# A change to a kernel

A Trainium2 kernel in Tile. Each change is traced through the code before it is run; then its result is given, and at the end why.

## The inputs

From the reference program:

~~~python
D_MODEL = 1024
BATCH = 1
SEQ = 1024
DEPTH = 2
CHUNK = 64
RMS_EPS = 1e-6
M_HEADS = 4
M_HEAD_DIM = D_MODEL // 4
M_WIDTH = M_HEADS * M_HEAD_DIM
CONV_K = 4
P_GROUPS = 4
P_WINDOWS = (2, 4, 8, 16)
P_GROUP_DIM = D_MODEL // 4
P_WIDTH = P_GROUPS * P_GROUP_DIM
A_IN = 3 * M_WIDTH + 2 * M_HEADS + 2 * P_WIDTH
A_OUT_IN = M_WIDTH + P_WIDTH
C_HEADS = 8
QK_NOPE = 128
QK_ROPE = 64
QK_HEAD = QK_NOPE + QK_ROPE
V_HEAD = 128
Q_LORA = 384
KV_LORA = 256
C_WIDTH = C_HEADS * V_HEAD
C_IN = Q_LORA + KV_LORA + QK_ROPE + C_WIDTH
ROPE_THETA = 10000.0
Q_BLOCK = 128
N_A = (DEPTH + 1) // 2
N_C = DEPTH // 2
kernel_name = 'hybrid_mlstm_pool_mla_stream'
_drawn_inputs = setup_inputs
def setup_inputs(seed: int = 0) -> dict:
    key = jax.random.key(seed)
    ks = list(jax.random.split(key, 32))
    f32 = jnp.float32
    def normal(shape, scale):
        return jax.random.normal(ks.pop(), shape, f32) * scale
    def gain(shape):
        return 1.0 + normal(shape, 0.02)
    x = normal((BATCH, SEQ, D_MODEL), 1.0)
    offsets = jax.random.randint(ks.pop(), (BATCH, 1), 0, 64) * CHUNK
    positions = (offsets + jnp.arange(SEQ)[None, :]).astype(jnp.int32)
    a_b_if = jnp.concatenate([normal((N_A, M_HEADS), 0.1),
                              jnp.linspace(3.0, 6.0, M_HEADS)[None, :] + normal((N_A, M_HEADS), 0.1)], axis=-1)
    return {
        'x': x,
        'positions': positions,
        'a_norm_g': gain((N_A, D_MODEL)),
        'a_w_in': normal((N_A, D_MODEL, A_IN), D_MODEL ** -0.5),
        'a_b_if': a_b_if,
        'a_conv_w': normal((N_A, CONV_K, M_WIDTH), CONV_K ** -0.5),
        'a_conv_b': normal((N_A, M_WIDTH), 0.02),
        'a_w_q': normal((N_A, M_HEADS, M_HEAD_DIM, M_HEAD_DIM), M_HEAD_DIM ** -0.5),
        'a_w_k': normal((N_A, M_HEADS, M_HEAD_DIM, M_HEAD_DIM), M_HEAD_DIM ** -0.5),
        'a_w_v': normal((N_A, M_HEADS, M_HEAD_DIM, M_HEAD_DIM), M_HEAD_DIM ** -0.5),
        'a_head_norm_g': gain((N_A, M_WIDTH)),
        'a_skip': gain((N_A, M_WIDTH)),
        'a_pool_w': normal((N_A, P_GROUPS, P_GROUP_DIM, P_GROUP_DIM), P_GROUP_DIM ** -0.5),
        'a_pool_scale': 1.0 + normal((N_A, P_WIDTH), 0.1),
        'a_w_out': normal((N_A, A_OUT_IN, D_MODEL), A_OUT_IN ** -0.5),
        'c_norm_g': gain((N_C, D_MODEL)),
        'c_w_in': normal((N_C, D_MODEL, C_IN), D_MODEL ** -0.5),
        'c_q_norm_g': gain((N_C, Q_LORA)),
        'c_kv_norm_g': gain((N_C, KV_LORA)),
        'c_w_uq': normal((N_C, Q_LORA, C_HEADS * QK_HEAD), Q_LORA ** -0.5),
        'c_w_ukv': normal((N_C, KV_LORA, C_HEADS * (QK_NOPE + V_HEAD)), KV_LORA ** -0.5),
        'c_qn_g': gain((N_C, QK_HEAD)),
        'c_kn_g': gain((N_C, QK_HEAD)),
        'c_w_out': normal((N_C, C_WIDTH, D_MODEL), C_WIDTH ** -0.5),
    }
def setup_inputs(seed=0):
    import zlib
    import numpy as np
    out = dict(_drawn_inputs(seed))
    spreads = {}
    factors = {'a_norm_g': 3.109,
     'a_conv_b': 4.9,
     'a_head_norm_g': 8.0,
     'a_skip': 8.0,
     'c_norm_g': 8.0,
     'c_q_norm_g': 8.0,
     'c_kv_norm_g': 8.0,
     'c_qn_g': 8.0,
     'c_kn_g': 8.0}
    for name, (base, spread) in spreads.items():
        noise = np.random.default_rng([zlib.crc32(name.encode()), seed]).standard_normal(out[name].shape)
        drawn = base * np.exp(spread * noise) if base else spread * noise
        out[name] = __import__('jax').numpy.asarray(drawn.astype(out[name].dtype))
    for name, factor in factors.items():
        out[name] = (out[name] * factor).astype(out[name].dtype)
    return out
~~~

## The kernel

This version passes the check below. Parts that the changes do not touch are left out, as marked.

~~~python
import numpy as np
from contextlib import ExitStack
import concourse.bacc as bacc
import concourse.bass as bass
import concourse.tile as tile
from concourse import mybir
from concourse.bass_utils import run_bass_kernel_spmd
from concourse.masks import make_identity
F32 = mybir.dt.float32
F32R = mybir.dt.float32r
I32 = mybir.dt.int32
AF = mybir.ActivationFunctionType
ALU = mybir.AluOpType
PSUM = bass.MemoryType.PSUM
DRAM = bass.MemoryType.DRAM
AX = mybir.AxisListType
P = 128
S = 1024
D = 1024
NT = S // P
KD = D // P
HALF = 512
EPS = 1e-6
M_HEADS = 4
HD = 256
# ... lines 26 to 28 left out
ROPE = 64
QKH = NOPE + ROPE
QL = 384
KVL = 256
QL_T = QL // P
KVL_T = KVL // P
A_XM, A_OM, A_GATE, A_ZM, A_XP, A_ZP = 0, 1024, 2048, 2056, 3080, 4104
C_CQ, C_CKV, C_KPE, C_Z = 0, QL, QL + KVL, QL + KVL + ROPE
# ... lines 37 to 41 left out
OUT_AHEAD = 3
PAD = 15
TRI = (0, 512, 896, 1152, 1280)
# ... lines 45 to 52 left out
    for _ in range(n):
# ... lines 54 to 64 left out
def hybrid(tc, ins, consts, out, dbg=None):
    nc = tc.nc
    ctx = ExitStack()
    with ctx:
        _hybrid(ctx, tc, nc, ins, consts, out, dbg)
def _hybrid(ctx, tc, nc, ins, consts, out, dbg):
    V, A, G, T, SY = nc.vector, nc.scalar, nc.gpsimd, nc.tensor, nc.sync
    x_in = ins["x"][0]
    out_d = out[0]
    def pool(name, bufs=1, **kw):
        return tc.tile_pool(name=name, bufs=bufs, reuse_waits="tile", **kw)
    cp = ctx.enter_context(tc.tile_pool(name="const", bufs=1))
    dp = ctx.enter_context(tc.tile_pool(name="dram", bufs=1, space=DRAM))
    pmm = ctx.enter_context(tc.tile_pool(name="pmm", bufs=5, space=PSUM))
    ptr = ctx.enter_context(tc.tile_pool(name="ptr", bufs=3, space=PSUM))
    y_d = dp.tile([2 * D, S], F32, name="y_d")
# ... lines 81 to 92 stand in the diff
    def add_rows(name, ap, n):
        nonlocal at
        pieces.append((at, n, ap))
        col[name] = at
        at += n
    add_rows("conv_w", ins["a_conv_w"][0].rearrange("c (k p) -> (c k) p", p=P), 32)
    add_rows("conv_b", ins["a_conv_b"].rearrange("o (k p) -> (o k) p", p=P), 8)
    add_rows("head_g", ins["a_head_norm_g"].rearrange("o (k p) -> (o k) p", p=P), 8)
    add_rows("skip", ins["a_skip"].rearrange("o (k p) -> (o k) p", p=P), 8)
    add_rows("pool_s", ins["a_pool_scale"].rearrange("o (k p) -> (o k) p", p=P), 8)
    add_rows("c_norm_g", ins["c_norm_g"].rearrange("o (k p) -> (o k) p", p=P), 8)
    add_rows("q_norm_g", ins["c_q_norm_g"].rearrange("o (k p) -> (o k) p", p=P), QL_T)
    add_rows("kv_norm_g", ins["c_kv_norm_g"].rearrange("o (k p) -> (o k) p", p=P), KVL_T)
    add_rows("qn_g", ins["c_qn_g"][:, 0:NOPE], 1)
# ... lines 107 to 119 left out
    def split(hi, lo, src, hi_eng="pool"):
        if hi_eng == "pool":
            i = G.tensor_scalar(hi, src, 1.0, 1.0, ALU.mult, ALU.mult)
        elif hi_eng == "act":
            i = A.copy(hi, src)
        else:
            i = V.tensor_copy(hi, src)
        return i, V.tensor_tensor(lo, src, hi.bitcast(F32), ALU.subtract)
    def split_scaled(hi, lo, src, scale):
        A.activation(hi, src, AF.Copy if isinstance(scale, float) else AF.Identity, scale=scale)
        V.scalar_tensor_tensor(lo, src, scale, hi.bitcast(F32), ALU.mult, ALU.subtract)
    def split_psum(hi, lo, src):
        A.copy(hi, src)
        V.tensor_tensor(lo, src, hi.bitcast(F32), ALU.subtract)
    def mm3(acc, terms, start=True, stop=True):
        n = len(terms)
        for i, ((lh, ll), (rh, rl)) in enumerate(terms):
            T.matmul(acc, lh, rh, start=start and i == 0, stop=False)
            T.matmul(acc, lh, rl, start=False, stop=False)
            T.matmul(acc, ll, rh, start=False, stop=stop and i == n - 1)
    wpool = {}
    def wload(shape, src, hi_eng="pool", own=None, into=None):
        n = int(np.prod(shape[1:]))
        queue = wpool.get("queue", SY)
        wp, WN, nst, nsp = wpool["now"] if own is None else own
        sp_, nst = wpool.get("stage", (wp, nst)) if own is None else (wp, nst)
        st = sp_.tile([P, WN], F32, name="w_st", tag="w_st", bufs=nst)
        if into is not None:
            flat = "p k n -> p (k n)"
            queue.dma_start(st[:, :n].rearrange("p (k n) -> p k n", n=shape[2]), src)
            split(into[0][:].rearrange(flat), into[1][:].rearrange(flat), st[:, :n], hi_eng)
            return into
        hi = wp.tile([P, WN], F32R, name="w_hi", tag="w_hi", bufs=nsp)
        lo = wp.tile([P, WN], F32R, name="w_lo", tag="w_lo", bufs=nsp)
        if len(shape) == 3:
            sv = st[:, :n].rearrange("p (k n) -> p k n", n=shape[2])
            hv = hi[:, :n].rearrange("p (k n) -> p k n", n=shape[2])
            lv = lo[:, :n].rearrange("p (k n) -> p k n", n=shape[2])
        else:
            sv, hv, lv = st[:, :n], hi[:, :n], lo[:, :n]
        queue.dma_start(sv, src)
        insts = split(hi[:, :n], lo[:, :n], st[:, :n], hi_eng)
        if wpool.pop("behind", None):
            for i in insts:
                tc.keep_in_program_order(i)
        return hv, lv
    def rstd_of(dst, ssq, n):
        V.tensor_scalar(dst, ssq, 1.0 / n, EPS, ALU.mult, ALU.add)
        shape = list(dst.shape)
        G.tensor_tensor(dst, dst, mhalf[:shape[0], 0:1].to_broadcast(shape), ALU.pow)
    mhalf = cp.tile([P, 1], F32, name="mhalf")
    V.memset(mhalf[:], -0.5)
    w_in = ins["a_w_in"][0]
    wctx = ExitStack()
    wpool["now"] = (wctx.enter_context(pool("weights")), 4 * (HD + 8), 2, 3)
# ... lines 175 to 182 stand in the diff
    bs = hp.tile([P, NT, 4], F32, name="bs", bufs=1)
    wst = hp.tile([P, 4, 4], F32, name="wst", bufs=1)
    wint = hp.tile([P, 4, 4], F32, name="wint", bufs=1)
    pcorr = hp.tile([P, 4, 16], F32, name="pcorr", bufs=1)
    vones = hp.tile([P, 2], F32, name="vones", bufs=1)
    vzero = hp.tile([P, 2], F32, name="vzero", bufs=1)
    def om_weights(h, parts=(0, 1)):
        width = HD + (8 if h == M_HEADS - 1 else 0)
        c0 = A_OM + h * HD
        res = []
        for kk in parts:
            wh, wl = wload([P, 4, width], w_in[kk * 512:(kk + 1) * 512, c0:c0 + width].rearrange("(k p) n -> p k n", p=P))
            res += [(wh[:, k, :], wl[:, k, :]) for k in range(4)]
# ... lines 196 to 204 stand in the diff
    def new_sig():
        sig = hp.tile([P, NT, HD], F32, name="sig", tag="sig", bufs=1)
# ... lines 207 to 217 stand in the diff
            A.activation(sq[:], xts[j][:], AF.Square, accum_out=rs[:])
            rstd_of(rs[:], rs[:], D)
            return rs
        def x_scale(j, rs):
            V.scalar_tensor_tensor(xts[j][:], xts[j][:], rs[:], gbc[:], ALU.mult, ALU.mult)
# ... lines 223 to 232 stand in the diff
        V.memset(vones[:, 0:1], 1.0)
# ... lines 234 to 265 stand in the diff
        for _ in range(n):
            if next(gen, gen) is gen:
                return
    def y_store(row0, half, src):
        SY.dma_start(y_d[row0:row0 + P, half * HALF:(half + 1) * HALF], src)
    def xm_pieces(h, xm, ws=(None, None)):
        for f in range(2):
            x0 = xm[f]
            V.memset(x0[:, PAD - 3:PAD], 0.0)
            def use(half, ps):
# ... lines 276 to 285 stand in the diff
            A.activation(acc, xm[f][:, t0 + PAD:t0 + PAD + HALF], AF.Identity,
                         bias=gcol("conv_b", ft), scale=gcol("conv_w", 3 * 8 + ft))
            for tap in range(3):
                V.scalar_tensor_tensor(acc, xm[f][:, t0 + PAD - 3 + tap:t0 + PAD - 3 + tap + HALF], gcol("conv_w", tap * 8 + ft),
# ... lines 290 to 351 stand in the diff
            return t[0:p, at:at + n]
        def small(n=NT):
            return area(0, n * 4).rearrange("p (n h) -> p n h", h=4)
        a1, a2, a3, lf = small(), small(), small(), small()
        V.scalar_tensor_tensor(a1[:], f_v, -1.0, f_v, ALU.mult, ALU.max)
        A.activation(a1[:], a1[:], AF.Exp, scale=-1.0)
        V.tensor_scalar(a2[:], a1[:], 1.0, None, ALU.add)
        A.activation(a3[:], a2[:], AF.Ln)
        V.scalar_tensor_tensor(a1[:], a2[:], -1.0, a1[:], ALU.add, ALU.subtract)
        V.reciprocal(a2[:], a2[:])
        V.tensor_tensor(a1[:], a1[:], a2[:], ALU.mult)
        V.tensor_tensor(a3[:], a3[:], a1[:], ALU.subtract)
        V.scalar_tensor_tensor(lf[:], f_v, 0.0, a3[:], ALU.min, ALU.subtract)
# ... lines 365 to 370 left out
        ps = ptr.tile([P, 512], F32, name="g_ps", tag="tr")
# ... lines 372 to 410 left out
        for i in range(NT):
# ... lines 412 to 415 left out
            dst = rr[:, :, c, TRI[ii] // P:TRI[ii + 1] // P].rearrange("p h j -> p j h")
            V.tensor_tensor(dst, a1[:, 0:n, :], r[:, i:i + n, :], ALU.add)
        pq = ptr.tile([P, 512], F32, name="g_pq", tag="tr")
        T.transpose(pq[0:80, 0:P], rr[:].rearrange("p h c n -> p (h c n)"), ident[:])
        rrow = area(1, P, 80)
        V.tensor_copy(rrow[:], pq[0:80, 0:P])
        SY.dma_start(rr_d[:].rearrange("h c (n p) -> (h c n) p", p=P), rrow[:])
        for i in range(4):
            V.tensor_tensor(a1[:, i, :], base[:, 4, :], base[:, i, :], ALU.subtract)
            V.tensor_tensor(a2[:, i, :], base[:, 4 + i, :], base[:, 4, :], ALU.subtract)
        V.tensor_tensor(a1[:, 0:4, :], a1[:, 0:4, :], bs[:, 0:4, :], ALU.add)
        mb = carry[:, 4, :].unsqueeze(1).broadcast_to([P, 4, 4])
        V.tensor_tensor(a1[:, 0:4, :], a1[:, 0:4, :], mb, ALU.subtract)
        A.activation(wst[:], a1[:, 0:4, :], AF.Exp)
# ... lines 430 to 456 stand in the diff
            vl = hb.tile([P, 4, HD + 2], F32R, name="vl", tag="vl", bufs=1)
            V.tensor_copy(vh[:, :, HD:HD + 2], vones[:].unsqueeze(1).broadcast_to([P, 4, 2]))
            V.tensor_copy(vl[:, :, HD:HD + 2], vzero[:].unsqueeze(1).broadcast_to([P, 4, 2]))
            self.vh, self.vl = vh, vl
            for jj in range(2):
                ps = pmm.tile([P, 512], F32, name="v_ps", tag="mm")
                for j2 in range(2):
                    js = slice((2 * jj + j2) * P, (2 * jj + j2 + 1) * P)
                    mm3(ps[:, j2 * HD:(j2 + 1) * HD],
                        [((xh[:, k, js], xl[:, k, js]), (wv[0][:, k, :], wv[1][:, k, :])) for k in range(2)])
                pv = ps[:].rearrange("p (j d) -> p j d", d=HD)
                split_psum(vh[:, 2 * jj:2 * jj + 2, 0:HD], vl[:, 2 * jj:2 * jj + 2, 0:HD], pv)
                yield
        def q(self, ws):
# ... lines 471 to 473 left out
            for f in range(2):
                fs = slice(f * P, (f + 1) * P)
# ... lines 476 to 478 left out
        def decay(self):
            h, c, rb = self.h, self.c, self.rb
            for i in range(4):
                tr = slice(TRI[i], TRI[i + 1])
# ... lines 483 to 485 left out
        def scores(self):
            rb, kh, kl, qh, ql = self.rb, self.kh, self.kl, self.qh, self.ql
            self.sh = sh = hb.tile([P, TRI[4]], F32R, name="sh", tag="sh", bufs=1)
            self.sl = sl_ = hb.tile([P, TRI[4]], F32R, name="sl", tag="sl", bufs=1)
            for i in range(4):
                n = HALF - i * P
                ks = slice(i * P, (i + 1) * P)
                tr = slice(TRI[i], TRI[i + 1])
# ... lines 494 to 497 left out
        def update(self):
            h, xc, vh, vl = self.h, self.xc, self.vh, self.vl
# ... lines 500 to 511 left out
            for i in range(4):
                for f, acc in enumerate((acc0, acc1)):
                    fs = slice(f * P, (f + 1) * P)
# ... lines 515 to 518 left out
        def outputs(self, sig):
            h, c, sh, sl_, vh, vl, qh, ql = self.h, self.c, self.sh, self.sl, self.vh, self.vl, self.qh, self.ql
            self.hs = hs = hb.tile([P, 4, HD], F32, name="hs", tag="hs", bufs=1)
            ssq = hb.tile([P, 4], F32, name="h_ssq", tag="h_ssq", bufs=2)
            for j in range(4):
# ... lines 524 to 526 left out
                for i in range(j + 1):
                    o = TRI[i] + (j - i) * P
                    terms.append(((sh[:, o:o + P], sl_[:, o:o + P]), (vh[:, i, :], vl[:, i, :])))
                mm3(ps[:, 0:HD + 2], terms)
                num = ps
                if self.state is not None:
                    sth, stl = self.state
                    pi = ptr.tile([P, 512], F32, name="i_ps", tag="tr")
                    js = slice(j * P, (j + 1) * P)
                    mm3(pi[:, 0:HD + 2], [((qh[:, k, js], ql[:, k, js]), (sth[:, k, :], stl[:, k, :])) for k in range(2)])
                    num = hb.tile([P, HD + 2], F32, name="num", tag="num", bufs=1)
                    A.activation(num[:], pi[:, 0:HD + 2], AF.Copy, scale=wint[:, j, h:h + 1])
                    V.tensor_tensor(num[:], ps[:, 0:HD + 2], num[:], ALU.add)
                den = num[:, HD:HD + 1]
                dn = hb.tile([P, 1], F32, name="dn", tag="dn", bufs=4)
                V.scalar_tensor_tensor(dn[:], den, -1.0, emt[:, tj, h:h + 1], ALU.mult, ALU.max)
# ... lines 543 to 550 stand in the diff
            rstd_of(rs[:], ssq[:], HD)
            for j in range(4):
                V.tensor_scalar(hs[:, j, :], hs[:, j, :], rs[:, j:j + 1], None, ALU.mult)
        def turn(self, xc):
            h, hs = self.h, self.hs
            for f in range(2):
                pt = ptr.tile([P, 512], F32, name="hT_ps", tag="tr")
                for j in range(4):
                    T.transpose(pt[:, j * P:(j + 1) * P], hs[:, j, f * P:(f + 1) * P], ident[:])
                V.scalar_tensor_tensor(xc[:, f, :], pt[:], gcol("head_g", 2 * h + f), xc[:, f, :], ALU.mult, ALU.add)
    def skip_scale(h, xc):
        for f in range(2):
            A.activation(xc[:, f, :], xc[:, f, :], AF.Copy, scale=gcol("skip", 2 * h + f))
    def head_w(name, h):
        return wload([P, 2, HD], ins[name][0, h].rearrange("(k p) n -> p k n", p=P))
    def qk_weights(h, res):
        wt = []
        for name in ("a_w_q", "a_w_k"):
            wp, WN, nst, nsp = wpool["now"]
            st = wp.tile([P, WN], F32, name="w_st", tag="w_st", bufs=nst)
            sv = st[:, 0:2 * HD].rearrange("p (k n) -> p k n", n=HD)
            SY.dma_start(sv, ins[name][0, h].rearrange("(k p) n -> p k n", p=P))
            hi = wp.tile([P, WN], F32R, name="w_hi", tag="w_hi", bufs=nsp)
            lo = wp.tile([P, WN], F32R, name="w_lo", tag="w_lo", bufs=nsp)
            ps = ptr.tile([P, 512], F32, name="wT_ps", tag="tr")
            for d in range(2):
                for k in range(2):
                    T.transpose(ps[:, d * HD + k * P:d * HD + (k + 1) * P], sv[:, k, d * P:(d + 1) * P], ident[:])
            split_psum(hi[:, 0:2 * HD], lo[:, 0:2 * HD], ps[:])
            wt.append([t[:, 0:2 * HD].rearrange("p (k n) -> p k n", n=HD) for t in (hi, lo)])
        yield
        (qh, ql), (kh, kl) = wt
        ah = hb.tile([P, 2, HD], F32R, name="ah", tag="ah", bufs=1)
        al = hb.tile([P, 2, HD], F32R, name="al", tag="al", bufs=1)
        ps = pmm.tile([P, 512], F32, name="a_ps", tag="mm")
        for f in range(2):
            fs = slice(f * P, (f + 1) * P)
            mm3(ps[:, f * HD:(f + 1) * HD], [((qh[:, d, fs], ql[:, d, fs]), (kh[:, d, :], kl[:, d, :])) for d in range(2)])
# ... lines 589 to 636 stand in the diff
        c1.split_c(xc1)
        run(c1.v(x_1, wv))
# ... lines 639 to 670 stand in the diff
        kp = order[4 * (inner - 1) + c]
        return y_d[kp * 256:(kp + 1) * 256, (2 - row) * HALF:(3 - row) * HALF].rearrange("(k p) t -> p k t", p=P)
    def w_src(inner, colb, c):
        kp = order[4 * (inner - 1) + c]
        return w_out[kp * 256:(kp + 1) * 256, (colb - 1) * HALF:colb * HALF].rearrange("(k p) n -> p k n", p=P)
    def fetch(pl, tag, bufs, src, n=2 * HALF):
        st = pl.tile([P, n], F32, name="o_" + tag, tag=tag, bufs=bufs)
        tc.keep_in_program_order(SY.dma_start(st[:, 0:2 * HALF].rearrange("p (k n) -> p k n", n=HALF), src))
        return st[:, 0:2 * HALF]
    def pair(t):
        return t.rearrange("p (k n) -> p k n", n=HALF)
    def operand(pl, tags, bufs, src, n=2 * HALF):
        hi = pl.tile([P, n], F32R, name=tags[0], tag=tags[0], bufs=bufs)
        lo = pl.tile([P, n], F32R, name=tags[1], tag=tags[1], bufs=bufs)
# ... lines 685 to 688 left out
    def b_op(src):
        wp, WN, nst, nsp = wpool["now"]
        return operand(wp, ("w_hi", "w_lo"), nsp, src, WN)
    def early(src):
        wp, WN, nst, nsp = wpool["now"]
        return fetch(wp, "w_st", nst, src, WN)
    L, R = slice(0, HALF), slice(HALF, D)
    def banks(n):
        kinds = [(pmm, "mm")] * 4 if n % 2 == 0 else [(pmm, "mm")] + [(ptr, "tr")] * 3
        return [bank.tile([P, 512], F32, name="o_ps", tag=tag) for bank, tag in kinds]
    def chunk_mm(pss, ao, bo, c, js=range(4)):
        for j in js:
            sl = slice(j * P, (j + 1) * P)
            mm3(pss[j][:], [((ao[0][:, k, sl], ao[1][:, k, sl]), (bo[0][:, k, :], bo[1][:, k, :])) for k in range(2)],
# ... lines 703 to 719 stand in the diff
    tctx = ExitStack()
    tp_ = tctx.enter_context(pool("sums_b"))
    x1t = [op.tile([P, D], F32, name="x1t", tag="x1t", bufs=8) for _ in range(NT)]
    S1, S2, T1, T2 = {}, {}, {}, {}
    ST, TMP = 6, 3
    def stage(src):
        return fetch(sp, "st", ST, src)
    def tmp():
        return sp.tile([P, 2 * HALF], F32, name="o_tmp", tag="tmp", bufs=4)[:]
# ... lines 729 to 742 left out
    def sums(n, c):
        if (n, c) in ops:
            return
        if n == 1:
            a_, b_ = raw[n, c] = tmp(), tmp()
# ... lines 748 to 758 left out
        elif n == 4:
            a_, w21 = raw[n, c]
# ... lines 761 to 766 left out
    def evict(n, j, ps):
        r1, r2 = x1t[4 + j], x1t[j]
        if n == 0:
            A.copy(r1[:, L], ps)
        elif n == 1:
            A.copy(r2[:, L], ps)
        elif n == 2:
            A.copy(r2[:, R], ps)
        elif n == 3:
            tt(r1[:, R], ps, r1[:, L], ALU.add)
            tt(r2[:, L], r1[:, R], r2[:, L], ALU.add)
            tt(r1[:, R], r1[:, R], r2[:, R], ALU.add)
            tt(r2[:, R], r2[:, L], r2[:, R], ALU.add)
            G.dma_start(r2[:], x_in[j * P:(j + 1) * P, :], accum_op=ALU.add)
        elif n == 4:
            tt(r2[:, L], r2[:, L], ps, ALU.subtract)
            G.dma_start(r1[:], x_in[(4 + j) * P:(5 + j) * P, :], accum_op=ALU.add)
        elif n == 5:
            tt(r1[:, L], ps, r1[:, L], ALU.add)
        else:
            tt(r1[:, R], ps, r1[:, R], ALU.add)
    def norm_stats(tp, srcs):
        ssq = tp.tile([P, 4], F32, name="nt_ssq", tag="nt_ssq", bufs=4)
        for j, xt in enumerate(srcs):
# ... lines 791 to 795 left out
        for j, xt in enumerate(srcs):
# ... lines 797 to 802 left out
            ps = ptr.tile([P, 512], F32, name="nt_ps", tag="tr")
# ... lines 804 to 853 left out
    pl = banks(6)
# ... lines 855 to 863 left out
    CW = C_Z // 2
# ... lines 865 to 867 left out
    def u_weights(c0):
        ws = []
        for k0 in range(0, KD, 3):
            kn = min(3, KD - k0)
            wh, wl = wload([P, kn, CW], w_c[k0 * P:(k0 + kn) * P, c0:c0 + CW].rearrange("(k p) n -> p k n", p=P))
            ws += [(wh[:, k, :], wl[:, k, :]) for k in range(kn)]
        return ws
    def u_tiles(c0, ws, js):
        for j in js:
            sl = slice(j * P, (j + 1) * P)
            ps = pmm.tile([P, 512], F32, name="u_ps", tag="mm")
            mm3(ps[:, 0:CW], [((x1h[:, k, sl], x1l[:, k, sl]), ws[k]) for k in range(KD)])
            A.copy(u[:, j, c0:c0 + CW], ps[:, 0:CW])
    ws = u_weights(0)
    u_tiles(0, ws, range(0, 4))
    x1_turn(1)
    octx.close()
    lc = ctx.enter_context(pool("lc", side="right"))
    cqh = lc.tile([P, QL_T, S], F32R, name="cqh", tag="cqh", bufs=1)
# ... lines 887 to 892 stand in the diff
    cgq = lc.tile([P, NT, ROPE], F32, name="cgq")
    sgq = lc.tile([P, NT, ROPE], F32, name="sgq")
    RH = ROPE // 2
    def rope(rp, src, cg, sg, n, eng):
        shape = [P, n, ROPE]
        ra = rp.tile(shape, F32, name="rope_a", tag=f"rope_a{n}", bufs=1 if n == NT else 2)
        rb = rp.tile(shape, F32, name="rope_b", tag=f"rope_b{n}", bufs=1 if n == NT else 2)
        eng.tensor_tensor(ra[:], src, cg, ALU.mult)
        eng.tensor_tensor(rb[:], src, sg, ALU.mult)
        eng.tensor_tensor(ra[:, :, 0:RH], ra[:, :, 0:RH], rb[:, :, RH:ROPE], ALU.subtract)
        eng.tensor_tensor(ra[:, :, RH:ROPE], ra[:, :, RH:ROPE], rb[:, :, 0:RH], ALU.add)
        return ra
    def rope_tables(rp, cgk, sgk):
# ... lines 906 to 909 left out
        pp = ptr.tile([P, 512], F32, name="pos_ps", tag="tr")
# ... lines 911 to 937 left out
        for k, part in ((k2, unit[0]), (k1, big[3]), (k1, big[4]), (k2, unit[1]), (k1, big[5]), (k1, big[6]),
                        (k2, unit[2]), (k1, big[7]), (k2, unit[3]), (k1, big[8])):
# ... lines 940 to 961 left out
        for c0, n in ((C_CQ, QL), (C_CKV, KVL)):
# ... lines 963 to 973 left out
        for c0, n, gname, dh, dl in ((C_CQ, QL, "q_norm_g", cqh, cql), (C_CKV, KVL, "kv_norm_g", ckh, ckl)):
# ... lines 975 to 980 left out
        wh, wl = wload([P, KD, P], w_c[:, C_Z + h * P:C_Z + (h + 1) * P].rearrange("(k p) n -> p k n", p=P))
        for half in range(2):
# ... lines 983 to 991 left out
    ws = u_weights(CW)
# ... lines 993 to 1000 left out
        sq = cin.tile([P, ROPE], F32, name="kpe_sq", tag="kpe_sq", bufs=2)
# ... lines 1002 to 1011 left out
    for src, dst in ((krh, kroh), (krl, krol)):
        for half in range(2):
# ... lines 1014 to 1023 left out
        wh, wl = wload([P, KVL_T, 2 * P], w_ukv[:, h * 2 * P:(h + 1) * 2 * P].rearrange("(k p) n -> p k n", p=P), own=wkv_own)
        knh = kvp.tile([P, S], F32R, name="knh", tag="knh", bufs=2)
        knl = kvp.tile([P, S], F32R, name="knl", tag="knl", bufs=2)
        vh = kvp.tile([P, NT, P], F32R, name="vh2", tag="vh2", bufs=2)
        vl = kvp.tile([P, NT, P], F32R, name="vl2", tag="vl2", bufs=2)
        rkb = kvp.tile([P, S], F32, name="rkb", tag="rkb", bufs=1)
        res += [knh, knl, vh, vl, rkb]
        ssq = kvp.tile([P, NT], F32, name="k_ssq", tag="k_ssq", bufs=2)
# ... lines 1032 to 1051 left out
        for half in range(2):
# ... lines 1053 to 1058 left out
        ps = ptr.tile([P, 512], F32, name="rk_ps", tag="tr")
# ... lines 1060 to 1180 left out
        later, after = [], []
# ... lines 1182 to 1292 left out
def kernel(**inputs):
    nc = bacc.Bacc("TRN2", target_bir_lowering=False, num_devices=1)
    arrays, ins, consts = {}, {}, {}
# ... lines 1296 to 1298 left out
        ins[name] = nc.dram_tensor(f"in_{name}_dram", a.shape, mybir.dt.from_np(a.dtype), kind="ExternalInput").ap()
    for name, a in _consts().items():
        arrays[f"const_{name}_dram"] = a
        consts[name] = nc.dram_tensor(f"const_{name}_dram", a.shape, mybir.dt.from_np(a.dtype), kind="ExternalInput").ap()
# ... lines 1303 to 1307 left out
~~~

## The check

Each version is built for the chip and then run in the instruction-level simulator with its race detector on. The run must end, and the outputs must be finite and agree with the reference within bounds. A version can fail by a data race, a semaphore race, a deadlock, NaN or inf, wrong values, a read of memory that it has not written, or a refusal by the build. The simulator fills memory that was never written with NaN and refuses most reads of bytes that still belong to an earlier tile. Tile gives a tile its slot at its first write; tiles of one tag take their slots in the order in which the code first writes them, while other ready work may be reordered; a deadlock over slots is found when the kernel is built. The race detector takes semaphore waits and drains, with what follows from them, as order. Queue order serves between TensorE's matmuls and transposes, except in the row-tile case below; on another engine it does not order a compute instruction's write after an earlier compute instruction's read, whatever the distance. It also counts as data races, when nothing orders them, two engines on one PSUM bank and 32-partition quadrant, reads included; two matmuls from different row tiles of one tiling mode into one bank and quadrant; and two Pool instructions in which different Q7 cores both read or both write the same 16 partitions, the cores being counted from each operand's start partition. A wait on an engine's compute instruction covers its earlier compute instructions. Most reads of SBUF or PSUM bytes last written under another tensor's name are refused, padding included.

## Change 1, to the kernel above

~~~diff
--- before.py
+++ after.py
@@ -81,12 +81,11 @@
     x1_d = dp.tile([S, D], F32, name="x1_d")
     rr_d = dp.tile([M_HEADS, 2, TRI[4]], F32, name="rr_d")
     z_d = dp.tile([D, S], F32, name="z_d")
+    zs_d = dp.tile([D, S], F32, name="zs_d")
     oz_d = dp.tile([D, S], F32, name="oz_d")
     rk_d = dp.tile([C_HEADS, S], F32, name="rk_d")
     ident = cp.tile([P, P], F32, name="ident")
     make_identity(nc, ident)
-    identr = cp.tile([P, P], F32R, name="identr")
-    V.tensor_copy(identr[:], ident[:])
     col = {}
     at = 0
     pieces = []
@@ -175,8 +174,19 @@
     xctx = ExitStack()
     hp = xctx.enter_context(pool("heads"))
     xp_ = xctx.enter_context(pool("xnT"))
-    xnh = xp_.tile([P, KD, S], F32R, name="xnh")
-    xnl = xp_.tile([P, KD, S], F32R, name="xnl")
+    def block(pl, name):
+        return tuple(pl.tile([P, 4, HALF], F32R, name=name + part, bufs=1) for part in ("h", "l"))
+    XB = {(r, c): block(xp_, f"x{r}{c}") for r in range(2) for c in range(2)}
+    sctx_ = ExitStack()
+    xs_ = sctx_.enter_context(pool("xsums", side="right"))
+    XS = [block(xs_, f"xs{i}") for i in range(4)]
+    def x_half(half, k):
+        b = XB[half, k // 4]
+        return b[0][:, k % 4, :], b[1][:, k % 4, :]
+    def x_tile(j, k):
+        b, sl = XB[j // 4, k // 4], slice((j % 4) * P, (j % 4 + 1) * P)
+        return b[0][:, k % 4, sl], b[1][:, k % 4, sl]
+    ph = {}
     gt = hp.tile([P, NT, 8], F32, name="gt", bufs=1)
     bif = hp.tile([P, 8], F32, name="bif", bufs=1)
     emt = hp.tile([P, NT, 4], F32, name="emt", bufs=1)
@@ -196,9 +206,8 @@
         return res
     def om_tile(h, sig, ws, j):
         width = HD + (8 if h == M_HEADS - 1 else 0)
-        sl = slice(j * P, (j + 1) * P)
         ps = pmm.tile([P, 512], F32, name="om_ps", tag="mm")
-        mm3(ps[:, 0:width], [((xnh[:, k, sl], xnl[:, k, sl]), ws[k]) for k in range(KD)])
+        mm3(ps[:, 0:width], [(x_tile(j, k), ws[k]) for k in range(KD)])
         A.activation(sig[:, j, :], ps[:, 0:HD], AF.Sigmoid)
         if width > HD:
             V.tensor_tensor(gt[:, j, :], ps[:, HD:width], bif[:], ALU.add)
@@ -207,11 +216,11 @@
         return sig
     with pool("xload") as tp:
         gbc = tp.tile([P, D], F32, name="gbc", bufs=1)
-        xts = []
+        xts = {}
         def load_x(j):
-            xt = tp.tile([P, D], F32, name="x_t", tag="x_t", bufs=8)
+            xt = tp.tile([P, D], F32, name="x_t", tag="x_t", bufs=5)
             SY.dma_start(xt[:], x_in[j * P:(j + 1) * P, :])
-            xts.append(xt)
+            xts[j] = xt
         def x_stats(j):
             rs = tp.tile([P, 1], F32, name="x_rs", tag="x_rs", bufs=4)
             sq = tp.tile([P, D], F32, name="x_sq", tag="x_sq", bufs=1)
@@ -223,10 +232,10 @@
         load_x(0)
         SY.dma_start(gbc[:], ins["a_norm_g"].to_broadcast([P, D]))
         x_scale(0, x_stats(0))
-        load_x(1)
+        load_x(4)
         ws = om_weights(M_HEADS - 1, (0,))
         ws += om_weights(M_HEADS - 1, (1,))
-        for j in range(2, NT):
+        for j in (1, 5, 2):
             load_x(j)
         SY.dma_start(bif[:], ins["a_b_if"].to_broadcast([P, 8]))
         SY.dma_start(pcorr[:].rearrange("p g w -> p (g w)"), consts["pool_corr"].to_broadcast([P, 64]))
@@ -234,32 +243,48 @@
         V.memset(vones[:, 1:2], 0.0)
         V.memset(vzero[:], 0.0)
         sig3 = new_sig()
-        def x_turn(j):
-            xt = xts[j]
-            js = slice(j * P, (j + 1) * P)
-            for k0 in range(0, KD, 4):
-                ps = ptr.tile([P, 512], F32, name="nt_ps", tag="tr")
-                for k in range(4):
-                    T.transpose(ps[:, k * P:(k + 1) * P], xt[:, (k0 + k) * P:(k0 + k + 1) * P], ident[:])
-                split_psum(xnh[:, k0:k0 + 4, js], xnl[:, k0:k0 + 4, js], ps[:].rearrange("p (k t) -> p k t", t=P))
-        x_scale(1, x_stats(1))
-        for j in range(NT):
-            if j + 2 < NT:
-                x_scale(j + 2, x_stats(j + 2))
-            x_turn(j)
-            if j > 0:
-                om_tile(M_HEADS - 1, sig3, ws, j - 1)
-            if j == 5:
+        def x_turn(p):
+            ts_ = slice(p * P, (p + 1) * P)
+            v = {}
+            for r in range(2):
+                for c in range(2):
+                    bank, tag = (pmm, "mm") if r and c else (ptr, "tr")
+                    ps = bank.tile([P, 512], F32, name="nt_ps", tag=tag)
+                    for k in range(4):
+                        T.transpose(ps[:, k * P:(k + 1) * P], xts[p + 4 * r][:, (4 * c + k) * P:(4 * c + k + 1) * P], ident[:])
+                    v[r, c] = ps[:].rearrange("p (k t) -> p k t", t=P)
+                    split_psum(XB[r, c][0][:, :, ts_], XB[r, c][1][:, :, ts_], v[r, c])
+            tmp_ = [hp.tile([P, PAD + S], F32, name="xsum", tag="px", bufs=2) for _ in range(2)]
+            s_ = [t[:, i * HALF:(i + 1) * HALF].rearrange("p (k t) -> p k t", t=P) for t in tmp_ for i in range(2)]
+            A.copy(s_[0], v[0, 0])
+            V.tensor_tensor(s_[2], v[1, 0], s_[0], ALU.subtract)
+            V.tensor_tensor(s_[0], v[0, 1], s_[0], ALU.add)
+            V.tensor_tensor(s_[1], s_[0], v[1, 0], ALU.subtract)
+            V.tensor_tensor(s_[3], v[1, 1], s_[1], ALU.subtract)
+            for i in range(4):
+                split(XS[i][0][:, :, ts_], XS[i][1][:, :, ts_], s_[i], "act")
+        x_scale(4, x_stats(4))
+        for p in range(4):
+            for j in (p + 1, p + 5):
+                if p < 3:
+                    if j not in xts:
+                        load_x(j)
+                    x_scale(j, x_stats(j))
+            x_turn(p)
+            if p > 0:
+                for j in (p - 1, p + 3):
+                    om_tile(M_HEADS - 1, sig3, ws, j)
+            if p == 2:
                 load_columns(tp)
-        om_tile(M_HEADS - 1, sig3, ws, NT - 1)
+        for j in (3, 7):
+            om_tile(M_HEADS - 1, sig3, ws, j)
     def feat_w(c0):
         return wload([P, KD, P], w_in[:, c0:c0 + P].rearrange("(k p) n -> p k n", p=P))
     def feat_pieces(c0, use, w=None):
         wh, wl = w or feat_w(c0)
         for half in range(2):
-            sl = slice(half * HALF, (half + 1) * HALF)
             ps = pmm.tile([P, 512], F32, name="fp_ps", tag="mm")
-            mm3(ps[:], [((wh[:, k, :], wl[:, k, :]), (xnh[:, k, sl], xnl[:, k, sl])) for k in range(KD)])
+            mm3(ps[:], [((wh[:, k, :], wl[:, k, :]), x_half(half, k)) for k in range(KD)])
             use(half, ps)
             yield
     def run(gen, n=10 ** 6):
@@ -276,10 +301,10 @@
                 A.copy(x0[:, PAD + half * HALF:PAD + (half + 1) * HALF], ps[:])
             yield from feat_pieces(A_XM + h * HD + f * P, use, ws[f])
     def new_xm():
-        return [hp.tile([P, PAD + S], F32, name="xm", tag="px", bufs=3) for _ in range(2)]
+        return [hp.tile([P, PAD + S], F32, name="xm", tag="px", bufs=2) for _ in range(2)]
     def conv(h, c, xm):
         t0 = c * HALF
-        xc = hp.tile([P, 2, HALF], F32, name="xc", tag="xc", bufs=2)
+        xc = ph["now"].tile([P, 2, HALF], F32, name="xc", tag="xc", bufs=4)
         for f in range(2):
             ft = 2 * h + f
             acc = xc[:, f, :]
@@ -290,62 +315,116 @@
                                        acc, ALU.mult, ALU.add)
             A.activation(acc, acc, AF.Silu)
         return xc
-    def xp_pieces(g, x0s):
+    def seven(c0, loc, done):
+        pp = ph["now"]
+        wp, WN, nst, nsp = wpool["now"]
+        N = 4 * 2 * P
+        def raw(kk):
+            st = wp.tile([P, WN], F32, name="w_st", tag="w_st", bufs=nst)
+            v = st[:, 0:N].rearrange("p (k n) -> p k n", n=2 * P)
+            SY.dma_start(v, w_in[kk * 512:(kk + 1) * 512, c0:c0 + 2 * P].rearrange("(k p) n -> p k n", p=P))
+            return v
+        def operands(src, n=2 * P):
+            hi = wp.tile([P, WN], F32R, name="w_hi", tag="w_hi", bufs=nsp)
+            lo = wp.tile([P, WN], F32R, name="w_lo", tag="w_lo", bufs=nsp)
+            hv, lv = (t[:, 0:4 * n].rearrange("p (k n) -> p k n", n=n) for t in (hi, lo))
+            split(hv, lv, src, "act")
+            return hv, lv
+        def product(w, f, x):
+            ps = pmm.tile([P, 512], F32, name="w7_ps", tag="mm")
+            fs = slice(f * P, (f + 1) * P)
+            mm3(ps[:], [((w[0][:, k, fs], w[1][:, k, fs]), (x[0][:, k, :], x[1][:, k, :])) for k in range(4)])
+            return ps[:]
+        def tt(o, a_, b_, op_):
+            V.tensor_tensor(o, a_, b_, op_)
+        F0, F1 = slice(0, P), slice(P, 2 * P)
+        r1, r2 = raw(0), raw(1)
+        ta, tb = (pp.tile([P, 4, 2 * P], F32, name=n_, tag=n_, bufs=1) for n_ in ("ta", "tb"))
+        od = operands(r1[:, :, F0], P)
+        tt(ta[:, :, F0], r1[:, :, F1], r1[:, :, F0], ALU.subtract)
+        tt(tb[:, :, F0], r2[:, :, F1], ta[:, :, F0], ALU.subtract)
+        tt(tb[:, :, F1], tb[:, :, F0], r2[:, :, F0], ALU.subtract)
+        oc = operands(tb[:])
+        tt(ta[:, :, F1], r2[:, :, F1], r1[:, :, F1], ALU.subtract)
+        ob = operands(ta[:])
+        A.copy(loc(0, 1), product(od, 0, XB[1, 0]))
+        yield
+        tt(loc(1, 1), product(oc, 0, XS[1]), loc(0, 1), ALU.add)
+        yield
+        tt(loc(0, 0), product(ob, 1, XS[2]), loc(1, 1), ALU.add)
+        yield
+        ps = product(ob, 0, XS[0])
+        tt(loc(1, 0), ps, loc(0, 0), ALU.add)
+        done(1, 0)
+        tt(loc(1, 1), ps, loc(1, 1), ALU.add)
+        yield
+        oa = operands(r2)
+        tt(loc(0, 0), loc(0, 0), product(oc, 1, XB[0, 1]), ALU.subtract)
+        done(0, 0)
+        yield
+        tt(loc(1, 1), product(oa, 1, XS[3]), loc(1, 1), ALU.add)
+        done(1, 1)
+        yield
+        tt(loc(0, 1), product(oa, 0, XB[1, 1]), loc(0, 1), ALU.add)
+        done(0, 1)
+        yield
+    def xp_unit(g, x0s):
         for f in range(2):
-            x0 = hp.tile([P, PAD + S], F32, name="px", tag="px", bufs=3)
+            x0 = hp.tile([P, PAD + S], F32, name="px", tag="px", bufs=2)
             G.memset(x0[:, 0:PAD], 0.0)
             x0s.append(x0)
-            def use(half, ps):
-                A.copy(x0[:, PAD + half * HALF:PAD + (half + 1) * HALF], ps[:])
-            yield from feat_pieces(A_XP + g * HD + f * P, use)
+        return seven(A_XP + g * HD, lambda f, half: x0s[f][:, PAD + half * HALF:PAD + (half + 1) * HALF], lambda f, half: None)
+    def gate_unit(c0, zs, then):
+        for f in range(2):
+            for half in range(2):
+                zs[f, half] = ph["now"].tile([P, HALF], F32, name="zp", tag="z", bufs=4)
+        def done(f, half):
+            A.activation(zs[f, half][:], zs[f, half][:], AF.Silu)
+            then(f, half, zs[f, half][:])
+        return seven(c0, lambda f, half: zs[f, half][:], done)
     def windows(g, x0s, half):
         w = WINDOWS[g]
-        mh = hb.tile([P, 2, HALF], F32R, name="mh", tag="xh", bufs=2)
-        ml = hb.tile([P, 2, HALF], F32R, name="ml", tag="xl", bufs=2)
+        mh = ph["now"].tile([P, 2, HALF], F32R, name="mh", tag="mh", bufs=1)
+        ml = ph["now"].tile([P, 2, HALF], F32R, name="ml", tag="ml", bufs=1)
         for f in range(2):
             x0 = x0s[f][:, half * HALF:half * HALF + PAD + HALF]
             src, at, step = x0, 0, 1
             while step < w:
-                dst = hp.tile([P, PAD + HALF], F32, name="pa", tag="pa", bufs=2)
+                dst = ph["now"].tile([P, PAD + HALF], F32, name="pa", tag="pa", bufs=2)
                 G.tensor_tensor(dst[:, at + step:], src[:, at + step:], src[:, at:PAD + HALF - step], ALU.add)
                 src, at, step = dst, at + step, 2 * step
             mean = src[:, PAD:]
             if half == 0:
                 V.tensor_tensor(mean[:, 0:16], mean[:, 0:16], pcorr[:, g, :], ALU.mult)
             V.scalar_tensor_tensor(mean, mean, 1.0 / w, x0[:, PAD:], ALU.mult, ALU.subtract)
-            split(mh[:, f, :], ml[:, f, :], mean)
+            split(mh[:, f, :], ml[:, f, :], mean, "act")
         return mh, ml
-    def zp_pieces(g, f, zs):
-        def use(half, ps):
-            z = hp.tile([P, HALF], F32, name="zp", tag="z", bufs=3)
-            A.activation(z[:], ps[:], AF.Silu)
-            zs.append(z)
-        yield from feat_pieces(A_ZP + g * HD + f * P, use)
-    def pool_out(g, f, wg, mixes, zs):
-        fs = slice(f * P, (f + 1) * P)
-        for half in range(2):
-            mh, ml = mixes[half]
-            ps = pmm.tile([P, 512], F32, name="pool_ps", tag="mm")
+    def pool_out(g, half, wg, mix, zs):
+        mh, ml = mix
+        for f in range(2):
+            fs = slice(f * P, (f + 1) * P)
+            ps = ptr.tile([P, 512], F32, name="pool_ps", tag="tr")
             mm3(ps[:], [((wg[0][:, k, fs], wg[1][:, k, fs]), (mh[:, k, :], ml[:, k, :])) for k in range(2)])
-            z = zs[half]
+            z = zs[f, half]
             V.scalar_tensor_tensor(z[:], ps[:], gcol("pool_s", 2 * g + f), z[:], ALU.mult, ALU.mult)
             y_store(D + g * HD + f * P, half, z[:])
-    def zm_pieces(h, xcs, ws=(None, None)):
-        for f in range(2):
-            def use(c, ps):
-                z = hp.tile([P, HALF], F32, name="z", tag="z", bufs=3)
-                A.activation(z[:], ps[:], AF.Silu)
-                y = xcs[c][:, f, :]
-                V.tensor_tensor(y, y, z[:], ALU.mult)
-                y_store(h * HD + f * P, c, y)
-            yield from feat_pieces(A_ZM + h * HD + f * P, use, ws[f])
+    def z_times(h, f, c, xcs, z):
+        y = xcs[c][:, f, :]
+        V.tensor_tensor(y, y, z, ALU.mult)
+        y_store(h * HD + f * P, c, y)
+    def zm_pieces(h, f, use, w=None):
+        def evict(c, ps):
+            z = ph["now"].tile([P, HALF], F32, name="z", tag="z", bufs=3)
+            A.activation(z[:], ps[:], AF.Silu)
+            use(c, z[:])
+        return feat_pieces(A_ZM + h * HD + f * P, evict, w)
     def gate_math():
         flat = "p j h -> p (j h)"
         i_v = gt[:, :, 0:4]
         f_v = gt[:, :, 4:8]
         scratch = []
         for _ in range(3):
-            scratch.append([hp.tile([P, HALF], F32, name="z", tag="z", bufs=3), 0])
+            scratch.append([ph["now"].tile([P, HALF], F32, name="z", tag="z", bufs=4), 0])
         def area(i, n, p=P):
             t, at = scratch[i]
             scratch[i][1] = at + n
@@ -430,27 +509,59 @@
         V.tensor_tensor(a2[:, 0:4, :], a2[:, 0:4, :], r[:, 4:8, :], ALU.add)
         V.tensor_tensor(a2[:, 0:4, :], a2[:, 0:4, :], mb, ALU.add)
         A.activation(wint[:], a2[:, 0:4, :], AF.Exp)
-    wxm = []
-    for f in range(2):
-        wpool["behind"] = True
-        wxm.append(feat_w(A_XM + (M_HEADS - 1) * HD + f * P))
+    pctx = ExitStack()
+    ph["now"] = pctx.enter_context(pool("pooling"))
     gate_math()
+    F = {}
+    def front(h):
+        xm = new_xm()
+        yield from xm_pieces(h, xm)
+        xc0 = conv(h, 0, xm)
+        x_0 = split_x([t[:, PAD:PAD + HALF] for t in xm])
+        xc1 = conv(h, 1, xm)
+        x_1 = split_x([t[:, PAD + HALF:PAD + S] for t in xm])
+        F[h] = xc0, xc1, x_0, x_1
+        yield
+    def store_z(h):
+        return lambda f, half, z: SY.dma_start(zs_d[h * HD + f * P:h * HD + (f + 1) * P, half * HALF:(half + 1) * HALF], z)
+    first = front(M_HEADS - 1)
+    for g in reversed(range(M_HEADS)):
+        x0s, zs = [], {}
+        run(xp_unit(g, x0s))
+        mix = windows(g, x0s, 0)
+        if g > 0:
+            run(gate_unit(A_ZM + g * HD, {}, store_z(g)))
+        zp = gate_unit(A_ZP + g * HD, zs, lambda f, half, z: None)
+        run(zp, 4)
+        wg = wload([P, 2, HD], ins["a_pool_w"][0, g].rearrange("(k p) n -> p k n", p=P), "act")
+        run(zp)
+        if g == 0:
+            run(first, 2)
+        pool_out(g, 0, wg, mix, zs)
+        mix = windows(g, x0s, 1)
+        if g == 0:
+            run(first, 2)
+        pool_out(g, 1, wg, mix, zs)
+    pctx.close()
+    sctx_.close()
+    pctx = ExitStack()
+    ph["now"] = pctx.enter_context(pool("memory"))
     bctx = ExitStack()
     hb = bctx.enter_context(pool("mlstm", side="right"))
+    def split_x(srcs, tags=("xh", "xl"), bufs=2):
+        xh = hb.tile([P, 2, HALF], F32R, name="xh", tag=tags[0], bufs=bufs)
+        xl = hb.tile([P, 2, HALF], F32R, name="xl", tag=tags[1], bufs=bufs)
+        for f in range(2):
+            split(xh[:, f, :], xl[:, f, :], srcs[f])
+        return xh, xl
     class Chunk:
         def __init__(self, h, c, state):
             self.h, self.c, self.state = h, c, state
             self.rb = hb.tile([P, TRI[4]], F32, name="rb", tag="rb", bufs=1)
             SY.dma_start(self.rb[:], rr_d[h:h + 1, c, :].to_broadcast([P, TRI[4]]))
-        def split_x(self, srcs, tags=("xh", "xl"), bufs=2):
-            xh = hb.tile([P, 2, HALF], F32R, name="xh", tag=tags[0], bufs=bufs)
-            xl = hb.tile([P, 2, HALF], F32R, name="xl", tag=tags[1], bufs=bufs)
-            for f in range(2):
-                split(xh[:, f, :], xl[:, f, :], srcs[f])
-            return xh, xl
         def split_c(self, xc):
             self.xc = xc
-            self.kh, self.kl = self.split_x([xc[:, f, :] for f in range(2)], ("kh", "kl"), 1)
+            self.kh, self.kl = split_x([xc[:, f, :] for f in range(2)], ("kh", "kl"), 1)
         def v(self, xhl, wv):
             xh, xl = xhl
             vh = hb.tile([P, 4, HD + 2], F32R, name="vh", tag="vh", bufs=1)
@@ -543,8 +654,7 @@
                 V.scalar_tensor_tensor(dn[:], den, 1.0, dn[:], ALU.mult, ALU.max)
                 V.reciprocal(dn[:], dn[:])
                 V.scalar_tensor_tensor(hs[:, j, :], num[:, 0:HD], dn[:], sig[:, tj, :], ALU.mult, ALU.mult)
-                sq = hb.tile([P, HD], F32, name="h_sq", tag="h_sq", bufs=1)
-                A.activation(sq[:], hs[:, j, :], AF.Square, accum_out=ssq[:, j:j + 1])
+                A.activation(self.rb[:, 0:HD], hs[:, j, :], AF.Square, accum_out=ssq[:, j:j + 1])
                 if j == 1:
                     yield
             rs = hb.tile([P, 4], F32, name="h_rs", tag="h_rs", bufs=2)
@@ -589,48 +699,49 @@
         flat = "p k n -> p (k n)"
         split_scaled(ah[:].rearrange(flat), al[:].rearrange(flat), ps[:], HD ** -0.5)
         res += [ah, al]
+    def om_pieces(h, sig):
+        ws = om_weights(h)
+        for j in range(NT):
+            om_tile(h, sig, ws, j)
+            yield
+    run(first)
     for h in reversed(range(M_HEADS)):
-        g = h
-        x0s = []
-        fill = xp_pieces(g, x0s)
-        xm = new_xm()
-        run(xm_pieces(h, xm, wxm if h == M_HEADS - 1 else (None, None)))
-        xc0 = conv(h, 0, xm)
-        c0 = Chunk(h, 0, None)
-        x_0 = c0.split_x([t[:, PAD:PAD + HALF] for t in xm])
-        xc1 = conv(h, 1, xm)
-        x_1 = c0.split_x([t[:, PAD + HALF:PAD + S] for t in xm])
+        xc0, xc1, x_0, x_1 = F.pop(h)
         if h == M_HEADS - 1:
-            sig = sig3
-            run(fill, 2)
+            sig, fill = sig3, iter(())
         else:
             sig = new_sig()
-            ws = om_weights(h)
-            for j in range(NT):
-                om_tile(h, sig, ws, j)
-        wv = head_w("a_w_v", h)
+            fill = om_pieces(h, sig)
+        held = []
+        if h:
+            ahead = front(h - 1)
+        else:
+            ahead = zm_pieces(0, 0, lambda c, z: held.append((c, z)))
+        c0 = Chunk(h, 0, None)
+        run(fill, 2)
         wa = []
         qk = qk_weights(h, wa)
         run(qk, 1)
-        v0 = c0.v(x_0, wv)
+        run(fill, 2)
+        v0 = c0.v(x_0, head_w("a_w_v", h))
         run(v0, 1)
         run(qk)
         run(v0)
         c0.split_c(xc0)
         c0.q(wa)
         c0.decay()
-        run(fill, 1)
+        run(fill, 2)
         c0.scores()
-        run(fill, 1)
+        run(fill)
         upd = c0.update()
         run(upd, 1)
         skip_scale(h, xc0)
         out0 = c0.outputs(sig)
         run(out0, 1)
-        run(fill, 1)
+        if h:
+            run(ahead, 1)
         run(upd)
         run(out0)
-        run(fill)
         wv = head_w("a_w_v", h)
         c1 = Chunk(h, 1, c0.after)
         c1.decay()
@@ -639,32 +750,29 @@
         c1.q(wa)
         skip_scale(h, xc1)
         c0.turn(xc0)
-        wg = wload([P, 2, HD], ins["a_pool_w"][0, g].rearrange("(k p) n -> p k n", p=P))
-        mixes = [windows(g, x0s, half) for half in range(2)]
-        zs = []
-        zp = zp_pieces(g, 0, zs)
-        run(zp, 1)
+        run(ahead, 1)
         c1.scores()
-        run(zp)
+        run(ahead, 1)
         out1 = c1.outputs(sig)
         run(out1, 1)
-        zs1 = []
-        zp = zp_pieces(g, 1, zs1)
-        run(zp, 1)
+        run(ahead)
         run(out1)
-        pool_out(g, 0, wg, mixes, zs)
-        run(zp)
-        pool_out(g, 1, wg, mixes, zs1)
         c1.turn(xc1)
-        if h > 0:
-            run(zm_pieces(h, (xc0, xc1)))
+        if h:
+            for f in range(2):
+                for c in range(2):
+                    z = ph["now"].tile([P, HALF], F32, name="z", tag="z", bufs=3)
+                    SY.dma_start(z[:], zs_d[h * HD + f * P:h * HD + (f + 1) * P, c * HALF:(c + 1) * HALF])
+                    z_times(h, f, c, (xc0, xc1), z[:])
+        for c, z in held:
+            z_times(0, 0, c, (xc0, xc1), z)
     bctx.close()
     w_out = ins["a_w_out"][0]
     octx = ExitStack()
     op = octx.enter_context(pool("aout", side="right"))
     actx = ExitStack()
     aop = actx.enter_context(pool("aops", side="right"))
-    order = [v for h in reversed(range(M_HEADS)) for v in (4 + h, h)]
+    order = list(reversed(range(2 * M_HEADS)))
     NC = 4
     AB, BB = 4, 3
     def y_src(inner, row, c):
@@ -703,17 +811,18 @@
                 start=c == 0, stop=c == NC - 1)
     def tt(o, a_, b_, op_):
         V.tensor_tensor(o, a_, b_, op_)
-    wz = [feat_w(A_ZM + f * P) for f in range(2)]
+    wz = feat_w(A_ZM + P)
     ops, raw = {}, {}
     raw1 = [(fetch(op, "x1t", 8, y_src(1, 1, c)), fetch(op, "x1t", 8, w_src(1, 1, c))) for c in range(NC)]
     a1 = [a_op(r[0]) for r in raw1]
     ops[0, 0] = (a1[0], b_op(raw1[0][1]))
-    zm0 = zm_pieces(0, (xc0, xc1), wz)
-    run(zm0, 2)
+    zm0 = zm_pieces(0, 1, lambda c, z: z_times(0, 1, c, (xc0, xc1), z), wz)
+    run(zm0, 1)
     ops[0, 1] = (a1[1], b_op(raw1[1][1]))
     run(zm0)
     for c in range(2, NC):
         raw[0, c] = a1[c], raw1[c][1]
+    pctx.close()
     xctx.close()
     sctx = ExitStack()
     sp = sctx.enter_context(pool("sums"))
@@ -887,6 +996,8 @@
     cql = lc.tile([P, QL_T, S], F32R, name="cql", tag="cql", bufs=1)
     ckh = lc.tile([P, KVL_T, S], F32R, name="ckh", tag="ckh", bufs=1)
     ckl = lc.tile([P, KVL_T, S], F32R, name="ckl", tag="ckl", bufs=1)
+    identr = lc.tile([P, P], F32R, name="identr")
+    V.tensor_copy(identr[:], ident[:])
     kroh = lc.tile([P, S], F32R, name="kroh", tag="kroh", bufs=1)
     krol = lc.tile([P, S], F32R, name="krol", tag="krol", bufs=1)
     sskpe = lc.tile([P, NT], F32, name="sskpe")
~~~

### Trace

1. Hunks in order.
- DRAM `zs_d` added; `identr` leaves `cp`.
- `xnh/xnl` become four `XB` hi/lo blocks [P,4,512]; new right-side pool `xsums` with four `XS` pairs; `x_half`, `x_tile`.
- `om_tile` uses `x_tile`.
- `x_t` bufs 8→5, load order 0,4,1,5,2.
- `x_turn(p)`: four PSUM tiles (three "tr", one "mm"), sums in two "px" tiles (bufs 2), split into `XS`.
- `feat_pieces` uses `x_half`; "px" bufs 3→2; "xc" moves to `ph["now"]`, bufs 4.
- `seven` (seven products; tags w_st, w_hi, w_lo, ta, tb, "mm"); `xp_unit`, `gate_unit`; `windows` with bufs-1 mh/ml; `pool_out` on "tr"; `z_times`, `zm_pieces`.
- New pooling phase, `front`, `store_z`, pools "pooling" and "memory".
- Square scratch goes into `rb`.
- Head loop reordered; `order` changed; tail `zm0`; `identr` recreated in `lc`.

2. SBUF space during `xload`, bytes per partition.
- weights: WN = 4·264 = 1056 floats = 4224 B; 2 + 3 + 3 slots = 33792.
- XB: 8·8192 = 65536. XS: 65536.
- heads: sig 8192; px (15+1024)·4 = 4156, about 4160 padded, ×2 = 8320; gt 256, bif 32, emt 128, bs 128, wst 64, wint 64, pcorr 256, vones and vzero 32 each, together 992. Sum 17504.
- These four make 182368. Const adds ident 512, mhalf and the column table (unprinted, some hundreds of bytes): about 183300.
- xload: gbc 4096, x_t 5·4096 = 20480, x_sq 4096, x_rs about 128: 28800, plus whatever `load_columns(tp)` takes, which is left out.
- Total about 212100. The Trainium skill, "SBUF — State Buffer", gives 224 KiB less a 16 KiB scratch, about 212992 usable. The printed tiles fit, with some 900 B for the unprinted ones.

3. Space in the pooling phase: ta, tb 8192; z 4·2048 = 8192; mh, ml 8192; pa 527·4 ≈ 2112·2 = 4224: 28800. Does "xc" (4·4096) land here too? `front(3)` has yields after f0h0, f0h1, f1h0, f1h1. `run(first, 2)` twice takes four `next` calls and stops at the fourth yield, before `conv`. So `xc` is allocated at `run(first)`, in "memory", and `split_x` and `hb` exist by then. Same 28800 as xload, fits alike. In the mLSTM phase XS (64 KiB) and pooling are closed, and memory takes 16384 + 6144.

4. x_t slots. Loads 0,4,1,5,2 fill five. p=0: scales 1 and 5, turns 0 and 4. p=1: j=2 present; j=6 is loaded into a slot freed by turn 0. p=2: loads 3 and 7 after turn 1 frees 1 and 5 (and 4 is already free). p=3 loads nothing. Each load waits only on earlier transposes.

5. PSUM in `x_turn`. Three "tr" tiles use the three slots, (1,1) uses "mm". ACT and DVE both read `v[0,0]`; these are accesses within one tile, which Tile serialises per bank. Each sum has one PSUM input at most: `V.tensor_tensor(s_[2], v[1, 0], s_[0], ...)`. `s_[0]` is overwritten after `s_[2]` reads it, a tracked WAR. The four `s_` regions cover columns 0..1023 of two tiles, each written before its split.

6. Algebra. Let A=X00, B=X01, C=X10, D=X11 (token half, feature half). XS0=A+B, XS1=A+B−C, XS2=C−A, XS3=D−A−B+C. Weights: a=r1F0, b=r1F1, c=r2F0, d=r2F1. taF0=b−a, tbF0=d−b+a, tbF1=d−b+a−c, taF1=d−b.
- P1 = aC; loc11 = aC + (d−b+a)(A+B−C) = (d−b+a)(A+B) − (d−b)C.
- loc00 = loc11 + (d−b)(C−A) = (d−b+a)B + aA.
- loc10 = loc00 + (b−a)(A+B) = dB + bA, as wanted for f=1, half 0.
- loc11 += (b−a)(A+B) gives d(A+B) + (b−d)C; adding d(D−A−B+C) gives dD + bC. Right.
- loc00 −= (d−b+a−c)B gives aA + (d−b+a)B − (d−b+a−c)B = aA + cB. Right.
- loc01 = aC + cD. Right.
All four match. `done(1, 0)` applies Silu to loc10, which no later line reads; loc00 is read for loc10 before its update.

7. Weight slots in `seven`. w_st (2): r1, r2. w_hi/w_lo (3): od, oc, ob, then oa after product 4, by which od's only reader has run. r2 is held until `oa = operands(r2)`. For zp, `run(zp, 4)` stops at the fourth yield, before oa. `wg` staging needs a w_st slot: r1 is dead after `ta[:, :, F1]`, so it gets one. wg hi takes od's slot, oa needs another: ob is finished after product 4. Live: oc, wg, oa = 3. At g=0, `first` loads feat_w f0 while wg is live and oc, oa are finished; f1 follows with wg live. No cycle.

8. "px" slots (2). Per g, `xp_unit` takes both; the previous g's `windows(g, x0s, 1)` is earlier in program order. At g=0, `run(first, 2)` calls `new_xm()` and writes xm[0] (`V.memset(x0[:, PAD - 3:PAD], 0.0)`, then copies) before `windows(0, x0s, 1)`, which still reads both x0s. So xm[0] has no slot until window 1 of f0 is done. Does window 1 depend on xm[0]? It needs pa slots (free) and mh/ml (bufs 1), released by `pool_out(0, 0)` matmuls, which need wg, mix and "tr" banks only. Different tags may be reordered, so the scheduler can run those first. The two fp_ps tiles hold 2 of 5 "mm" slots and block nothing needed. No cycle on the printed lines.

9. "z" slots (4) in pooling. `gate_math` holds three scratch tiles; zm's four follow after it finishes. In `seven` the first writes go (0,1), (1,1), (0,0), (1,0); four slots serve them. zp's tiles wait for the `store_z` DMAs, which depend on nothing later. zs tiles free after `pool_out`, ahead of the next g. mh of half 1 follows `pool_out(g, 0)`. mh of the next g, half 0, follows `pool_out(g, 1)`. Closed.

10. Head loop. "xh/xl" (2): front(h−1) splits in `run(ahead)`, after the three xm steps: `next` 1..3 end at f1h0, and the last call finishes. x_0 and x_1 of h were consumed by `c0.v` and `c1.v` earlier. "xc" (4): two for h, two for h−1. "px": xm of h is dead after front(h). At h=0, `held` keeps two of three z tiles until `z_times`; the tail's `zm0` follows. `sig` (1) of h is written after `outputs` of h+1. All eight `om_tile`s run before `c0.outputs`.

11. `zs_d`: written for g=3,2,1, all four (f, half); read for h=3,2,1, same slices. h=0 is computed directly: f0 in `held`, f1 in the tail.

12. `order` = [7..0]. `raw1` uses inner 1, kp 7,6,5,4, pooling rows, all stored in the pooling phase. kp 0 comes last, after `zm0`. `y_src` and `w_src` share kp, so the sum is unchanged.

13. `rb[:, 0:HD]` as scratch: c0's `scores` read rb earlier; `update` as printed does not take rb, though lines 500 to 511 are left out. c1's rb (bufs 1) waits for `run(out0)`, which precedes `Chunk(h, 1, ...)`. `identr` is written in `lc` right after creation; its uses are left out.

14. Weighing. Algebra and slot counts close. The open risk is space, about 900 B of margin with unprinted tiles, a refusal if exceeded. Next is the g=0 xm write ahead of `windows(g, x0s, 1)`, closed because `pool_out(g, 0, wg, mix, zs)` does not depend on xm. Hi/lo splits keep the rounding small. The forecast is a pass.

Verdict before the run: it passes the check (chance of passing: 66 in 100).

### Result

The version deadlocked.

~~~text
DeadlockException: Deadlock detected!
Tile xh_3903 (needed by I-3905, InstTensorScalarPtr from kernel.py::121) is waiting for a slot of tag 'kh' of pool 'mlstm' (bufs=1); all of that tag's slots are held by xh_3549.
Tile vh_3909 (needed by I-3911, InstTensorCopy from kernel.py::569) is waiting for a slot of tag 'vh' (without tag= or offset=, a tile's tag is its name) of pool 'mlstm' (bufs=1); all of that tag's slots are held by vh_3498.
Tile vl_3910 (needed by I-3912, InstTensorCopy from kernel.py::570) is waiting for a slot of tag 'vl' (without tag= or offset=, a tile's tag is its name) of pool 'mlstm' (bufs=1); all of that tag's slots are held by vl_3499.
Tile xm_4702 (needed by I-4704, InstMemset from kernel.py::299) is waiting for a slot of tag 'px' of pool 'heads' (bufs=2); all of that tag's slots are held by xm_3780, xm_3781.
Tile rb_3893 (needed by I-3894, InstDMACopy from kernel.py::561) is waiting for a slot of tag 'rb' (without tag= or offset=, a tile's tag is its name) of pool 'mlstm' (bufs=1); all of that tag's slots are held by rb_3352.
Tile w_hi_3431 (needed by I-3438, InstTensorCopy from kernel.py::131) is waiting for a slot of tag 'w_hi' (without tag= or offset=, a tile's tag is its name) of pool 'weights' (bufs=3); all of that tag's slots are held by w_hi_3355, w_hi_3361, w_hi_3420.
Tile w_st_3887 (needed by I-3890, InstDMACopy from kernel.py::159) is waiting for a slot of tag 'w_st' (without tag= or offset=, a tile's tag is its name) of pool 'weights' (bufs=2); all of that tag's slots are held by w_st_3492, w_st_3783.
Tile z_4269 (needed by I-4270, InstDMACopy from kernel.py::765) is waiting for a slot of tag 'z' (without tag= or offset=, a tile's tag is its name) of pool 'memory' (bufs=3); all of that tag's slots are held by z_4257, z_4261, z_4265.
Tile kT_ps_3743 (needed by I-3744, InstMatmult from kernel.py::618) is waiting for a slot of tag 'tr' of pool 'ptr' (bufs=3); all of that tag's slots are held by kT_ps_3733, kT_ps_3738, wT_ps_3433.
[cut]
~~~

## Trying a fix

The decisive line is w_hi_3431, the a_w_k operand of `qk_weights`: tag w_hi has three slots, held by w_hi_3355 and w_hi_3361 (the two parts of `om_weights`) and w_hi_3420 (a_w_q). The change's `run(fill, 2)` issues two of eight `om_tile`s before `qk_weights`, and each tile reads both parts, so with a_w_q, a_w_k and a_w_v five slots are wanted. The last om tiles follow v_ps and a_ps in tag mm. Those tiles need a_w_v and a_w_k, queued behind w_hi_3431, so the om parts are never released: a cycle. The lines for kh, vh, rb, z and kT_ps follow from it; the message is cut. All eight tiles must precede `qk_weights`, as in the version before. Each further slot would cost 8448 bytes during xload, which has less than 900 left.

~~~diff
--- before.py
+++ after.py
@@ -719,5 +719,5 @@
             ahead = zm_pieces(0, 0, lambda c, z: held.append((c, z)))
         c0 = Chunk(h, 0, None)
-        run(fill, 2)
+        run(fill)
         wa = []
         qk = qk_weights(h, wa)
~~~

In code order both om operands are then dead before a_w_q and a_w_k take slots; q, k and v make exactly three. Later `fill` calls find the generator finished. In the rest of the head loop, the front weights and a_w_v also stay within three, and px, xc, xh and z close in program order. No space is added. What remains is a fault hidden by this one, in left-out lines or in the values of the seven-product sums. Chance of passing: 77 in 100.

The patched version passed the check.

The run confirms that the first `run(fill)` removes the cycle; the patched version was not run on a chip. It cures the fault for the check but gives up the interleaving of the `om_tile`s with the head's work. "All eight tiles must precede `qk_weights`" is false: by the printed slot counts, `fill` could also start behind `run(qk)` and `run(v0)`. Nor is a_w_k "queued behind w_hi_3431": it is that tile.

## Why change 1 failed

The rule is Tile's: a tile gets its slot at its first write, and tiles of one tag are first written in code order. The slot count is in the code: `w_hi` has 3. Before the change `for j in range(NT): om_tile(h, sig, ws, j)` ran to its end ahead of `head_w` and `qk_weights`, so no half-finished generator held weight slots when those two took theirs.

On a chip. The build stops while the instructions are being ordered, so no program exists and nothing reaches a chip.

The trace in hindsight. Step 7 counted `w_hi` only under "Weight slots in `seven`". Step 10, on the head loop, counted "xh/xl", "xc", "px", "z" and `sig`, but no weight tag. Its line "All eight `om_tile`s run before `c0.outputs`" states program order and assumed that the tiles could get that far. It never asked what the suspended `fill` holds.

Step 14's "slot counts close" does not hold for the failing version. The sums of step 2 and the algebra of step 6 recount correctly. The two risks that step 14 weighed are not what failed: the patched version adds no space, leaves the "px" order of step 8 as it was, and passed.

To carry over. When a change interleaves a generator with other work, count the tiles that the generator holds across its yields against `bufs` for every shared tag, at each new allocation in between. Then check whether the readers that would free a slot stand, in another tag's write order, behind work that needs that slot.
